# A change to a kernel

A Trainium2 kernel in raw Bass. Each change is traced through the code before it is run; then its result is given, and at the end why.

## The inputs

From the reference program:

~~~python
D_MODEL = 2048
BATCH = 1
SEQ = 256
DEPTH = 1
DEC_BATCH = 8
DEC_SEQ = 1
PAST_LEN = 2048
PAGE_SIZE = 128
F32 = jnp.float32
HEAD_DIM = 128
RET_HEADS = D_MODEL // (2 * HEAD_DIM)
NSA_HEADS = D_MODEL // (2 * HEAD_DIM)
NSA_KV_HEADS = 2
RET_W = RET_HEADS * HEAD_DIM
NSA_W = NSA_HEADS * HEAD_DIM
KV_W = NSA_KV_HEADS * HEAD_DIM
MIX_W = RET_W + NSA_W
RET_CHUNK = 128
RET_ROPE_THETA = 10000.0
ROPE_THETA = 500000.0
ROT_DIM = HEAD_DIM // 4
CMP_BLOCK = 64
SEL_TOPK = 16
WINDOW = 512
WIN_Q_BLOCK = 128
SEL_Q_BLOCK = 64
N_GROUPS = 4
EXPERTS_PER_GROUP = 8
N_EXPERTS = N_GROUPS * EXPERTS_PER_GROUP
EXPERT_TOPK = 2
D_EXPERT = 512
MOE_BLOCK = 128
LN_EPS = 1e-5
GN_EPS = 1e-5
NEG = -1e30
DEEPNORM_ALPHA = (2 * DEPTH) ** 0.25
DEEPNORM_BETA = (8 * DEPTH) ** -0.25
SPLITS = (RET_W, RET_W, RET_W, RET_W, NSA_W, KV_W, KV_W, KV_W, KV_W, KV_W, KV_W, NSA_HEADS * 3)
IN_W = sum(SPLITS)
kernel_name = 'retnet_nsa_hymba_hmoe_deepnorm_step'
~~~

The reference program's inputs, by name, type and shape:

~~~text
x_prompt: float32 [1, 256, 2048]
x_sample: float32 [8, 1, 2048]
cache_cmp_k: float32 [1, 160, 128, 2, 128]
cache_cmp_v: float32 [1, 160, 128, 2, 128]
cache_sel_k: float32 [1, 160, 128, 2, 128]
cache_sel_v: float32 [1, 160, 128, 2, 128]
cache_win_k: float32 [1, 8, 512, 2, 128]
cache_win_v: float32 [1, 8, 512, 2, 128]
state_ret: float32 [1, 8, 8, 128, 128]
page_table: int32 [8, 16]
w_in: float32 [1, 2048, 6680]
w_cmp_k: float32 [1, 64, 128]
w_cmp_v: float32 [1, 64, 128]
ret_gn_g: float32 [1, 1024]
w_o: float32 [1, 2048, 2048]
ln1_g: float32 [1, 2048]
ln1_b: float32 [1, 2048]
w_group: float32 [1, 2048, 4]
b_group: float32 [1, 4]
w_expert: float32 [1, 2048, 32]
b_expert: float32 [1, 32]
w_gate: float32 [1, 32, 2048, 512]
w_up: float32 [1, 32, 2048, 512]
w_down: float32 [1, 32, 512, 2048]
ln2_g: float32 [1, 2048]
ln2_b: float32 [1, 2048]
~~~

## The kernel

This version passes the check below. Parts that the changes do not touch are left out, as marked.

~~~python
from contextlib import ExitStack
import numpy as np
import concourse.bass as bass
from concourse import mybir
F32 = mybir.dt.float32
I32 = mybir.dt.int32
ALU = mybir.AluOpType
F32R = mybir.dt.float32r
ACT = mybir.ActivationFunctionType
AX_X = mybir.AxisListType.X
P = 128
D = 2048
KT = D // P
NP_TOK, NS_TOK = 256, 8
T = NP_TOK + NS_TOK
TOK = ((0, 128), (128, 128), (256, 8))
DH = 128
H = 8
KV = 2
G = H // KV
# ... lines 21 to 25 left out
PAST, PAGE, CB = 2048, 128, 64
NPAGE = PAST // PAGE
NBLK = PAST // CB
WIN = 512
TOPK = 16
NG, EPG, NE, DE = 4, 8, 32, 512
# ... lines 32 to 64 left out
def constants():
    p = np.arange(P)
    log_g = np.log1p(-np.exp2(-5.0 - np.arange(H, dtype=np.float64)))
    rel = p[None, :] - p[:, None]
    dmask = np.concatenate([np.where(rel >= 0, np.exp(np.maximum(rel, 0) * g), 0.0) for g in log_g], 1)
    causal = np.concatenate([np.zeros((P, P)), np.where(p[None] <= p[:, None], 0.0, NEG)], 1)
    cmp_ok = np.concatenate([((np.arange(4)[None] + 1) * CB - 1 <= (p + P * t)[:, None]) for t in (0, 1)], 1)
    places = np.concatenate([np.arange(NP_TOK), np.full(NS_TOK, PAST)])
# ... lines 73 to 78 left out
    prompt = [
        ("ident", np.eye(P)), ("dmask", dmask), ("causal", causal),
# ... lines 81 to 105 left out
    b33 = np.arange(NBLK + 1)
# ... lines 107 to 109 left out
    sample = [
# ... lines 111 to 114 left out
        ("gamma", np.tile(np.exp(log_g)[:, None], (P // H, 1))),
# ... lines 116 to 118 left out
class Counter:
# ... lines 120 to 123 left out
    def leave(self, turns):
        assert self.k == self.per, (self.k, self.per)
# ... lines 126 to 128 left out
    def link(self, ins):
        ins.then_inc(self.sem, 1)
        self.k += 1
        self.eng.wait_ge(self.sem, self.value())
class Memory:
    pass
def view(base, first, *dims):
    v = base[:, first:first + int(np.prod(dims))]
    if len(dims) == 1:
        return v
    names = "abcd"[:len(dims)]
    return v.rearrange(f"p ({' '.join(names)}) -> p {' '.join(names)}", **dict(zip(names, dims)))
class Taker:
    def __init__(self, base, first, end):
        self.base, self.at, self.end = base, first, end
    def __call__(self, *dims):
        v = view(self.base, self.at, *dims)
        self.at += int(np.prod(dims))
        assert self.at <= self.end, (self.at, self.end)
# ... lines 148 to 164 left out
GROUP_COLS = KV_COLS + tuple(NQ + 2 * DH * r for r in range(4)) + tuple(
    c + 2 * DH * r for r in range(4) for c in (RQ, RK, RV, RG))
N_TILES = 2 * len(GROUP_COLS)
Q_TILE, R_TILE = 12, 20
# ... lines 169 to 174 left out
N_UNITS, N_FRONT_UNITS = 32, 9
ND = 8
def phase_f(nc, block, a, o, m, sem):
    arena, ps, ft, cst = m.arena, m.ps, m.xt, m.cst
    _, CP = constants()[0]
    c_ = lambda n, r=P: cst[0:r, CP[n][0]:CP[n][0] + CP[n][1]]
# ... lines 181 to 184 left out
    gath, wsl = take(2, 8, KV * DH), take(2, 8, DH)
    wrep = take(2, DH)
    w_gl, gl_sb = take(KT, 32), take(T)
    tok = take(6, 2, KV * DH)
    cw = take(2, 2, KV * DH)
    kt, ck_t, v_t = take(2, KV, T), take(KV, T), take(2, NP_TOK)
# ... lines 191 to 196 left out
    kc4, vc4 = take(KV, 4), take(KV * DH)
    gates, gate_s = take(2, NGL), take(NGL)
    zero = take(KV * DH)
# ... lines 200 to 202 left out
    s1, o1, o_n = take(2, P), take(2, P), take(2, 2, P)
    k_out = take(H, DH)
    stats, agg, rstd = take(2, 2, 6), take(2, 2, 2), take(2, 2)
    gn_t = take(H)
    page_of, half_of, gather_row, eighth, unit_row = (take(n).bitcast(I32) for n in (2, 8, 8, NS_TOK, 16))
    s_t, rows = m.s_t, m.rows
    names = (
# ... lines 210 to 212 left out
        "r_q r_k r_v r_g r_tr r_kv r_attd r_s r_s1 r_o r_var r_std r_on r_turn r_ft ret_out "
        "gl_wide seq_in seq_ready ct_in s_rows s_rows_in s_kept pooled rows_in rows_ready gath_free wsl_free ")
    S = {n: sem(n) for n in names.split()}
# ... lines 216 to 221 left out
    by_head = lambda g: s_t[:, g].rearrange("p (s h) -> p h s", h=H)
    kv_rows = {SK: lambda kv: kv5[:, 4 + kv], WK: lambda kv: kvw[:, kv], CK: lambda kv: kv5[:, kv],
               CV: lambda kv: kv5[:, 2 + kv], SV: lambda kv: kv5[:, 6 + kv], WV: lambda kv: kvw[:, 2 + kv]}
    m.front = S
    is_rope_r = lambda n: n >= R_TILE and (n - R_TILE) % 8 < 4
    v_reads = [is_rope_r(n) for n in range(N_TILES)]
    @block.sync
    def _(sp):
        for pair, col in enumerate(GROUP_COLS):
            if pair >= FRONT_SLOTS:
                sp.wait_ge(S["tile_done"], 2 * (pair - FRONT_SLOTS) + 2)
            if pair == 1:
                sp.dma_start(cst[:, 0:a["const_p"].shape[1]], a["const_p"]).then_inc(S["consts_in"], 16)
# ... lines 235 to 239 left out
        sp.wait_ge(S["gath_free"], N_UNITS - 1)
        window_in(sp, a, m, 0)
        window_in(sp, a, m, 1)
        sp.wait_ge(S["wsl_free"], N_UNITS // 2 - 1)
        window_in(sp, a, m, 4)
    @block.gpsimd
    def _(pool):
# ... lines 247 to 254 left out
        for u in range(N_UNITS):
            kind, rows8, g = u // 16, u // 2 % 8, u % 2
            if u == N_FRONT_UNITS + 2:
                for s in range(NS_TOK):
# ... lines 259 to 261 left out
            if g == 0:
                if u >= 4:
                    pool.wait_ge(S["wsl_free"], u // 2 - 1)
                pool.dma_start(wsl[:, u // 2 % 2], a[("w_cmp_k", "w_cmp_v")[kind]][rows8 * 8:rows8 * 8 + 8, :]
# ... lines 266 to 269 left out
            pool.indirect_dma_start(
                out=gath[:, g].rearrange("p a b -> p (a b)"), out_offset=None,
                in_=a[("cmp_k", "cmp_v")[kind]].rearrange("r (a c) -> (r a) c", a=2),
                in_offset=bass.IndirectOffsetOnAxis(ap=unit_row[:, at:at + 1], axis=0),
            ).then_inc(gathered[g], 16)
        pool.wait_ge(S["n_out"], H)
# ... lines 276 to 279 left out
        for b in (2, 3):
            pool.wait_ge(S["tile_done"], N_TILES - 8 + 2 * b)
# ... lines 282 to 286 left out
    def _(act):
# ... lines 288 to 299 left out
        def take_tile(n):
# ... lines 301 to 304 left out
            elif n < 6:
                A.copy(ck_t[:, n % 2], bank).then_inc(S["a_free"], 1)
            elif n < Q_TILE:
# ... lines 308 to 311 left out
            elif n < R_TILE:
# ... lines 313 to 316 left out
            else:
                r, j = (n - R_TILE) // 8, (n - R_TILE) % 8
# ... lines 319 to 324 left out
                elif j in (6, 7):
# ... lines 326 to 344 left out
        for n in range(N_TILES + 3):
# ... lines 346 to 349 left out
            if n == 13:
                act.dma_start(gn_t, a["gn_g"].rearrange("a (h d) -> d (a h)", h=H), allow_slow_non_contiguous=True).then_inc(S["gn_in"], 16)
# ... lines 352 to 361 left out
            if n == 10:
                act.wait_ge(S["c4_ready"], 1)
                A.copy(kc4, ps[:, 4, 0:8].rearrange("p (k b) -> p k b", k=KV))
# ... lines 365 to 368 left out
            if n == 13:
                act.wait_ge(S["gl_fold"], 1)
                A.activation(gates, ps[:, 5, 0:64].rearrange("p (t c) -> p t c", t=2)[:, :, 0:NGL], ACT.Sigmoid)
                A.activation(gate_s[0:NS_TOK], ps[0:NS_TOK, 5, 64:64 + NGL], ACT.Sigmoid).then_inc(S["gates_in"], 1)
                act.wait_ge(S["gates_in"], 1)
                act.dma_start(m.ps_g, gate_s[0:NS_TOK]).then_inc(S["gate_out"], 16)
# ... lines 375 to 378 left out
            if Q_TILE + 3 <= n < R_TILE + 3:
                act.wait_ge(S["n_pt"], n - Q_TILE - 2)
                A.copy(prob_t[:, 0:512], ps[:, 4, :]).then_inc(S["a_pt"], 1)
            if n >= R_TILE + 5 and (n - R_TILE) % 8 in (5, 6):
                retained(2 * ((n - R_TILE) // 8) + (n - R_TILE) % 8 - 5)
            if n == N_TILES - 1:
                act.wait_ge(S["r_s1"], H)
                act.dma_start(o["p_ret"].rearrange("a b h d e -> d (a b h) e"), k_out).then_inc(S["ret_out"], 16)
            if n < N_TILES and not v_reads[n]:
                take_tile(n)
            if Q_TILE + 1 <= n < R_TILE + 1:
                exps(n - Q_TILE - 1)
            if Q_TILE + 3 <= n < R_TILE + 3:
                i = n - Q_TILE - 3
                act.wait_ge(S["n_o"], i + 1)
                A.copy(ft[:, H + i, 0:NP_TOK], ps[:, 7, 0:NP_TOK]).then_inc(S["n_out"], 1)
            if n >= R_TILE + 6:
                r, j = (n - R_TILE) // 8, (n - R_TILE) % 8
# ... lines 397 to 405 left out
    def _(v):
        done = m.dve = Counter(v, m.dve_done)
# ... lines 408 to 416 left out
        def rope_full(n):
            r, j = (n - R_TILE) // 8, (n - R_TILE) % 8
# ... lines 419 to 430 left out
        def peaks(i):
            u = i % 2
            v.wait_ge(S["n_s"], i + 1)
            v.scalar_tensor_tensor(prob1[:, u], ps[:, 2, :].rearrange("p (b k) -> p b k", b=2), SCALE,
                                   causal.unsqueeze(1).broadcast_to([P, 2, 256]), ALU.mult, ALU.add)
            v.scalar_tensor_tensor(prob0[:, u], ps[:, 3, 0:256].rearrange("p (b k) -> p b k", b=2), SCALE,
                                   causal[:, P:256].unsqueeze(1).broadcast_to([P, 2, P]), ALU.mult, ALU.add)
            done.link(v.scalar_tensor_tensor(probc[:, u], ps[:, 3, 256:264].rearrange("p (t k) -> p t k", t=2), SCALE,
                                             c_("cmp_add").rearrange("p (t k) -> p t k", t=2), ALU.mult, ALU.add))
            v.tensor_reduce(mx[:, u, 1, 0:2], prob1[:, u], AX_X, ALU.max)
            v.tensor_reduce(mx[:, u, 0, 0:2], prob0[:, u], AX_X, ALU.max)
            done.link(v.tensor_reduce(mx[:, u, :, 2:3], probc[:, u].unsqueeze(2), AX_X, ALU.max))
            v.tensor_scalar(nm[:, u], mx[:, u], -1.0, None, ALU.mult).then_inc(S["n_max"], 1)
        def shares(i):
            u, kv, g = i % 2, i // G, i % G
            v.wait_ge(S["n_exp"], i + 1)
            if i == 0:
                v.wait_ge(S["gates_in"], 1)
            v.tensor_tensor(probc[:, u], probc[:, u], c_("cmp_ok").rearrange("p (t k) -> p t k", t=2), ALU.mult)
            done.link(v.reciprocal(rc[:, u], sm[:, u]))
            gate0 = g * 3 + kv * 12
            v.tensor_tensor(rc[:, u, :, 0:2], rc[:, u, :, 0:2], gates[:, :, gate0 + 1:gate0 + 3], ALU.mult)
            done.link(v.tensor_tensor(rc[:, u, :, 2:3], rc[:, u, :, 2:3], gates[:, :, gate0:gate0 + 1], ALU.mult))
            v.tensor_tensor(probc[:, u], probc[:, u], rc[:, u, :, 2:3].broadcast_to([P, 2, 4]), ALU.mult)
            v.tensor_tensor(prob0[:, u], prob0[:, u], rc[:, u, 0, 0:2].unsqueeze(2).broadcast_to([P, 2, P]), ALU.mult)
            done.link(v.tensor_tensor(prob1[:, u], prob1[:, u], rc[:, u, 1, 0:2].unsqueeze(2).broadcast_to([P, 2, 256]), ALU.mult))
            v.sem_inc(S["n_prob"], 1)
        def masked(h):
            v.wait_ge(S["r_tr"], h + 1)
            v.tensor_tensor(att[:, h % 2], ps[:, 4 + h % 2, 0:256].rearrange("p (c i) -> p c i", c=2),
                            c_("dmask")[:, h * P:(h + 1) * P].unsqueeze(1).broadcast_to([P, 2, P]), ALU.mult).then_inc(S["r_attd"], 1)
        def states(h):
            v.wait_ge(S["r_s"], h + 1)
            done.link(v.tensor_copy(s1[:, h % 2], ps[:, 6, 0:P]))
            v.scalar_tensor_tensor(k_out[:, h], s1[:, h % 2], c_("c_dec")[:, h:h + 1], ps[:, 6, P:2 * P], ALU.mult, ALU.add
                                   ).then_inc(S["r_s1"], 1)
        def normed(h):
            u = h % 2
            v.wait_ge(S["r_o"], h + 1)
            bank = ps[:, 4 + u]
            done.link(v.tensor_copy(o1[:, u], bank[:, P:2 * P]))
            v.bn_stats(stats[:, u, 0], bank[:, 0:P])
            done.link(v.scalar_tensor_tensor(o1[:, u], bank[:, 2 * P:3 * P], c_("q_dec")[:, h:h + 1], o1[:, u], ALU.mult, ALU.add))
# ... lines 474 to 479 stand in the diff
            v.tensor_scalar(o_n[:, u, 1], o1[:, u], agg[:, u, 1, 0:1], rstd[:, u, 1:2], ALU.subtract, ALU.mult).then_inc(S["r_on"], 1)
        def gated(h):
            v.wait_ge(S["r_turn"], h + 1)
            v.wait_ge(S["a_free"], sum(not f for f in v_reads[0:R_TILE + 8 * (h // 2) + 6 + h % 2 + 1]))
# ... lines 484 to 496 stand in the diff
            v.sem_inc(S["gath_free"], 1)
            if g:
                v.sem_inc(S["wsl_free"], 1)
        v.wait_ge(S["rows_in"], 48)
        pages = page_of.unsqueeze(2).broadcast_to([P, 2, 4])
        done.link(v.tensor_scalar(gather_row.rearrange("p (g q) -> p g q", g=2), pages, 8, None, ALU.mult))
        done.link(v.tensor_tensor(gather_row, gather_row, half_of, ALU.add))
        by_eight = unit_row.rearrange("p (r a) -> p r a", a=2)
        v.tensor_scalar(by_eight[:, :, 0], gather_row, 2, None, ALU.mult)
        v.tensor_scalar(by_eight[:, :, 1], gather_row, 2, 1, ALU.mult, ALU.add).then_inc(S["rows_ready"], 1)
        done.link(v.memset(m.pooled, 0.0))
        v.wait_ge(S["consts_in"], 16)
        v.wait_ge(S["wrep_in"], 64)
        pooled = 0
        for n in range(N_TILES + 3):
            if n == R_TILE:
                v.wait_ge(S["gn_in"], 16)
                v.wait_ge(S["seq_in"], 16 * (1 + NS_TOK))
# ... lines 515 to 519 left out
            if Q_TILE + 1 <= n < R_TILE + 1:
                i = n - Q_TILE - 1
                rope_low(q_t[:, i % 3], Q_TILE + i, by_head(G_Q)[:, i]).then_inc(S["n_roped"], 1)
            if Q_TILE + 2 <= n < R_TILE + 2:
                shares(n - Q_TILE - 2)
            if Q_TILE + 3 <= n < R_TILE + 3:
# ... lines 526 to 528 left out
            if n == 9:
                v.wait_ge(S["tok_in"], 4)
                for k in (0, 1):
                    last = v.tensor_tensor(
                        cw[:, k].rearrange("p t (k d) -> p (t k) d", d=DH),
                        tok[:, 2 + k].rearrange("p t (k d) -> p (t k) d", d=DH),
                        wrep[:, k].unsqueeze(1).broadcast_to([P, 2 * KV, DH]), ALU.mult)
                last.then_inc(S["cw_ready"], 1)
            r, j = (n - R_TILE) // 8, (n - R_TILE) % 8
            late = n >= R_TILE + 5
# ... lines 539 to 541 left out
                masked(2 * r + 1)
            if n < N_TILES and v_reads[n]:
                rope_full(n)
            if late and j == 5:
                states(2 * r)
            if late and j == 6:
                normed(2 * r)
                states(2 * r + 1)
            if late and j == 7:
                normed(2 * r + 1)
                gated(2 * r)
            if late and j == 0:
# ... lines 554 to 564 stand in the diff
        def half(n, part):
            if part == 0 and n >= 2:
                name = "v_free" if v_reads[n - 2] else "a_free"
                pe.wait_ge(S[name], sum(f == v_reads[n - 2] for f in v_reads[0:n - 1]))
            if n == 0:
                pe.wait_ge(loaded[part], 16)
            slot = n // 2 % FRONT_SLOTS
            if n % 2 == 0:
                pe.wait_ge(w_full[slot][part], 16 * (n // 2 // FRONT_SLOTS + 1))
            cols = slice(n % 2 * DH, n % 2 * DH + DH)
            for k in range(8 * part, 8 * part + 8):
                last = pe.matmul(ps[:, n % 2, 0:T], ring[:, slot, k, cols], x[:, k, :],
# ... lines 577 to 631 left out
        def pair_tiles(h):
            u = h % 2
            pe.wait_ge(S["a_free"], sum(not f for f in v_reads[0:R_TILE + 8 * (h // 2) + 4 + u + 1]))
            pe.wait_ge(S["r_q"], h + 1)
            pe.wait_ge(S["r_k"], h + 1)
            if h < 2:
                pe.wait_ge(S["n_out"], H)
# ... lines 639 to 664 left out
        def turn_out(h):
# ... lines 666 to 668 left out
            for t in (0, 1):
                last = pe.transpose(ps[:, 7, t * P:(t + 1) * P], o_n[:, h % 2, t], ident)
# ... lines 671 to 678 left out
        def fold_logits():
# ... lines 680 to 682 left out
            pe.matmul(ps[0:NS_TOK, 5, 64:64 + NGL], gl_sb[:, 256:T], c_("fold"), start=True, stop=True).then_inc(S["gl_fold"], 1)
        def compress():
            pe.wait_ge(S["cw_ready"], 1)
            for t in (0, 1):
                for kv in range(KV):
# ... lines 688 to 693 left out
        def sample_rows():
            pe.wait_ge(S["a_free"], sum(not f for f in v_reads))
            pe.wait_ge(S["r_kv"], H)
# ... lines 697 to 699 left out
        for n in range(N_TILES + 3):
            last_tile = n >= N_TILES
            r, j = (n - R_TILE) // 8, (n - R_TILE) % 8
            late = n >= R_TILE + 5
# ... lines 704 to 718 left out
            if Q_TILE + 3 <= n < R_TILE + 3:
# ... lines 720 to 736 left out
            if Q_TILE + 1 <= n < R_TILE + 1:
                scores(n - Q_TILE - 1)
            if Q_TILE + 3 <= n < R_TILE + 3:
# ... lines 740 to 744 left out
def pages_in(pool, a, m, i):
    name, b = (("sel_k", i) if i < NS_TOK else ("sel_v", i - NS_TOK))
    pool.indirect_dma_start(out=m.pages[i % 4].rearrange("p a b -> p (a b)"), out_offset=None, in_=a[name],
                            in_offset=bass.IndirectOffsetOnAxis(ap=m.seq_row[:, b:b + 1], axis=0)).then_inc(m.page_full[i % 4], 16)
def window_in(sp, a, m, i):
    name, b = (("win_k", i) if i < NS_TOK else ("win_v", i - NS_TOK))
    sp.dma_start(m.windows[:, i % N_WIN, :], a[name][b].rearrange("(p j) c -> p (j c)", j=4)).then_inc(m.win_full[i % N_WIN], 16)
def phase_s(nc, block, a, o, m, sem):
    arena, ps, xt, ident, tr = m.arena, m.ps, m.xt, m.cst[:, 0:P], m.s_t
    (_, CP), (_, CS), _ = constants()
    s_ = lambda n, r=P: m.ct[0:r, CS[n][0]:CS[n][0] + CS[n][1]]
    pages, windows = m.pages, m.windows
    w = Taker(arena, 4096, 8192)
# ... lines 758 to 767 stand in the diff
    score, selrow = w(NBLK + 1), w(NBLK + 1)
    mx, nm, sums, rc = (w(2, 2) for _ in range(4))
    m32 = w(32)
    cm, cn, csum, crc = (w(1) for _ in range(4))
    stats, agg, std = w(6), w(2), w(1)
# ... lines 773 to 784 stand in the diff
        "s_in s_kqv s_st_new s_st_o s_osum s_or s_var s_std s_gated s_ft s_ftin s_q s_kct s_kct_in s_c s_cexp s_cmax s_cprob "
        "s_imp s_rank s_selb s_turned s_keys s_scored s_peak s_mxt s_top s_back s_nm s_exp s_tot s_prob s_pt s_pt_a s_pt_v "
        "s_vst s_out_a s_out_v s_ot s_fin s_cpout ")
    S = {n: sem(n) for n in names.split()}
    st_in, st_out = [sem(f"s_st_in{n}") for n in range(3)], [sem(f"s_st_out{n}") for n in range(3)]
    units = lambda t, u, f: t[:, :, 64 * f + ND * u:64 * f + ND * (u + 1), :].rearrange("s h d e -> (s h) (d e)")
    N_IN, KEPT = 128, 32
    front = m.front
    @block.sync
    def _(sp):
        def state_in(u):
            for f in (0, 1):
                sp.dma_start(s_old[u % 3][64 * f:64 * f + 64].rearrange("p d e -> p (d e)"), units(a["state"], u, f)
                             ).then_inc(st_in[u % 3], 16)
        sp.wait_ge(front["tile_done"], N_TILES)
        state_in(0)
        state_in(1)
        state_in(2)
        sp.wait_ge(front["gath_free"], N_UNITS)
# ... lines 804 to 820 stand in the diff
        project_in(sp, a, m, 0)
        for b in (6, 7):
            sp.wait_ge(S["s_vst"], b - 5)
            window_in(sp, a, m, NS_TOK + b)
        sp.wait_ge(S["s_scored"], 2 * NS_TOK)
        for n in range(1, N_EARLY):
            project_in(sp, a, m, n)
        sp.wait_ge(front["kv_out"], 160)
        sp.wait_ge(front["win_moved"], 32)
    @block.gpsimd
    def _(pool):
        pool.wait_ge(front["gate_out"], 16)
        pool.dma_start(gate[0:64, :], m.ps_g.rearrange("s (h t) -> (s h) t", t=3)).then_inc(S["s_in"], 16)
        pool.dma_start(gnr[0:64, :], a["gn_rows"]).then_inc(S["s_in"], 16)
        pool.wait_ge(front["s_kept"], KEPT)
        for h in (0, 1):
            pool.dma_start(v_new[0:4, h, 0, :], m.kv5_d[4 * h:4 * h + 4, 6:8, :].rearrange("s x d -> s (x d)")).then_inc(S["s_in"], 16)
            pool.dma_start(v_new[0:4, h, 1, :], m.kvw_d[4 * h:4 * h + 4, 2:4, :].rearrange("s x d -> s (x d)")).then_inc(S["s_in"], 16)
            pool.dma_start(gate2[:, h, :], m.ps_g[4 * h:4 * h + 4, :].rearrange("s (h t) -> (s h) t", t=3).unsqueeze(0).broadcast_to([4, 32, 3])
                          ).then_inc(S["s_in"], 16)
# ... lines 841 to 852 left out
    def _(act):
# ... lines 854 to 858 left out
        def turned_probs(h):
            act.wait_ge(S["s_pt"], h + 1)
            A.copy(pt[:, h], ps[:, h, :].rearrange("p (j r) -> p j r", j=4)).then_inc(S["s_pt_a"], 1)
        def keep_out(q):
            act.wait_ge(S["s_vst"], 2 * q + 2)
            A.copy(outs[:, 2 * q:2 * q + 2, :], ps[:, 4 + q, :].rearrange("p (b d) -> p b d", b=2)).then_inc(S["s_out_a"], 1)
        for i in range(2 * NS_TOK):
            if i >= 2:
                act.wait_ge(S["s_scored"], i - 1)
            for c in range(5):
                n = 5 * i + c
# ... lines 870 to 876 stand in the diff
                act.wait_ge(S["s_cmax"], 1)
                A.activation(prob_c[0:64, :], prob_c[0:64, :], ACT.Exp, bias=cn[0:64], accum_out=csum[0:64]).then_inc(S["s_cexp"], 1)
            if i == 11:
                exps(0)
            if i == 14:
# ... lines 882 to 893 stand in the diff
        act.wait_ge(S["s_ftin"], 1)
    @block.vector
    def _(v):
        done = m.dve
        def state(u):
            s, wide = s_old[u % 3], lambda row: row[:, ND * u:ND * (u + 1)].unsqueeze(2).broadcast_to([P, ND, DH])
            done.link(v.tensor_tensor(prod, v_row.unsqueeze(1).broadcast_to([P, ND, DH]), wide(k_row), ALU.mult))
# ... lines 901 to 913 stand in the diff
                                   SCALE, sel[:, h].unsqueeze(1).broadcast_to([P, 4, P]), ALU.mult, ALU.add)
            done.link(v.tensor_scalar(probw[:, h, 0:P], ps[:, 2 + 2 * h, 0:P], SCALE, None, ALU.mult))
            done.link(v.memset(probw[0:32, h, 0:1], NEG))
            v.tensor_reduce(mx[:, h, 0:1], prob[:, h, :], AX_X, ALU.max)
            v.tensor_reduce(mx[:, h, 1:2], probw[:, h, :], AX_X, ALU.max).then_inc(S["s_peak"], 1)
        def top(h):
            v.wait_ge(S["s_mxt"], h + 1)
            done.link(v.tensor_reduce(m32[0:2, :], ps[0:2, 3, 0:P].rearrange("p (c r) -> p r c", c=4), AX_X, ALU.max))
            v.tensor_copy(m_row[0:2, :].rearrange("p (c r) -> p c r", c=4), m32[0:2, :].unsqueeze(1).broadcast_to([2, 4, 32])
                          ).then_inc(S["s_top"], 1)
        def negated(h):
            v.wait_ge(S["s_back"], h + 1)
            v.tensor_scalar(nm[:, h, :], ps[:, 3, 404:406], -1.0, None, ALU.mult).then_inc(S["s_nm"], 1)
        def shares(h):
            v.wait_ge(S["s_tot"], h + 1)
            done.link(v.reciprocal(rc[:, h, :], ps[:, 3, 408:410]))
            done.link(v.tensor_tensor(rc[:, h, :], rc[:, h, :], gate2[:, h, 1:3], ALU.mult))
            v.tensor_scalar(prob[:, h, :], prob[:, h, :], rc[:, h, 0:1], None, ALU.mult)
            v.tensor_scalar(probw[:, h, :], probw[:, h, :], rc[:, h, 1:2], None, ALU.mult).then_inc(S["s_prob"], 1)
        def turned_probs(h):
            v.wait_ge(S["s_pt"], h + 1)
            v.tensor_copy(pt_w[:, h, :], ps[:, 3, 0:P])
            v.tensor_copy(pt_n[0:4, h].rearrange("p a r -> p (a r)"), ps[0:4, 3, 128:192])
            v.tensor_copy(pt_c[:, h, :], ps[:, 3, 192:256]).then_inc(S["s_pt_v"], 1)
        def keep_out(q):
# ... lines 939 to 945 stand in the diff
        for kv in range(KV):
            v.tensor_copy(q_kv[:, kv].rearrange("p (s k g) -> p s k g", s=NS_TOK, k=KV)[:, :, kv, :], qs[:, :, kv, :])
        for h in (0, 1):
            for kv in range(KV):
                last = v.tensor_copy(q_own[:, 256 * h:256 * h + 288].rearrange("p (b x) -> p b x", b=4)[:, :, 36 * kv:36 * kv + 4],
                                     qs[:, 4 * h:4 * h + 4, kv, :])
        last.then_inc(S["s_q"], 1)
        v.tensor_tensor(halves, ident[:, 0:64], ident[:, 64:P], ALU.add)
        v.wait_ge(S["s_kqv"], 1)
        v.tensor_copy(k_row, ps[:, 4, 0:64])
        v.tensor_copy(q_row, ps[:, 4, 64:P])
        done.link(v.tensor_copy(v_row, ps[:, 4, P:2 * P]))
# ... lines 958 to 964 stand in the diff
        done.link(v.scalar_tensor_tensor(pc, ps[0:64, 3, 0:256].rearrange("p (s b) -> p s b", s=NS_TOK), SCALE,
                                         own_add.broadcast_to([64, 8, NBLK]), ALU.mult, ALU.add))
        done.link(v.tensor_reduce(cm[0:64], prob_c[0:64, :], AX_X, ALU.max))
        v.tensor_scalar(cn[0:64], cm[0:64], -1.0, None, ALU.mult).then_inc(S["s_cmax"], 1)
# ... lines 969 to 975 stand in the diff
        done.link(v.tensor_tensor(pc, pc, own.broadcast_to([64, 8, NBLK]), ALU.mult))
# ... lines 977 to 982 stand in the diff
        v.memset(score[0:16, 0:1], -NEG)
        done.link(v.memset(score[0:16, NBLK - 1:NBLK + 1], -NEG))
        other = score[0:16, :].unsqueeze(1).broadcast_to([16, NBLK + 1, NBLK + 1])
        mine = score[0:16, :].unsqueeze(2).broadcast_to([16, NBLK + 1, NBLK + 1])
        v.tensor_tensor(cmpt[0:16], other, mine, ALU.is_gt)
        done.link(v.tensor_tensor(eqt[0:16], other, mine, ALU.is_equal))
        done.link(v.tensor_tensor(eqt[0:16], eqt[0:16], s_("earlier", 16).rearrange("p (a b) -> p a b", a=NBLK + 1), ALU.mult))
# ... lines 990 to 1024 stand in the diff
        id64 = ident[0:64, 0:64]
        def turns(i):
            b, kv = i // 2, i % 2
            for c in range(5):
                n = 5 * i + c
                if c == 0 and kv == 0:
                    pe.wait_ge(m.page_full[b % 4], 16 * (b // 4 + 1))
                if c == 4 and kv == 0:
                    pe.wait_ge(m.win_full[b % N_WIN], 16 * (b // N_WIN + 1))
                if n >= 3:
                    pe.wait_ge(S["s_keys"], n - 2)
                elif n == 2:
                    pe.wait_ge(front["r_ft"], H)
                for j in range(4):
                    rows = pages[b % 4][:, 4 * c + j, :] if c < 4 else windows[:, b % N_WIN, j * KV * DH:(j + 1) * KV * DH]
# ... lines 1040 to 1061 left out
        def turn_probs(h):
# ... lines 1063 to 1068 left out
            pe.transpose(ps[:, 3, 192:256], prob_c[0:64, h * P:(h + 1) * P], id64).then_inc(S["s_pt"], 1)
        def values(b):
            h, u, i = b // 4, b % 4, NS_TOK + b
            cols = slice((b % 2) * 256, (b % 2) * 256 + 256)
            if b == 0:
                pe.wait_ge(S["s_keys"], 10 * NS_TOK)
# ... lines 1075 to 1086 left out
            pe.matmul(out[0], pt_c[:, h, 32 * h:32 * h + 32], m.pooled[:, 1, h, :], start=False, stop=True).then_inc(S["s_vst"], 1)
        def fold(q):
            pe.wait_ge(S["s_out_v" if q % 2 else "s_out_a"], q // 2 + 1)
            for b in (2 * q, 2 * q + 1):
                for kv in range(KV):
# ... lines 1092 to 1101 left out
        for i in range(2 * NS_TOK + 1):
            if i < 2 * NS_TOK:
                turns(i)
            if i == 0:
                pe.wait_ge(front["pooled"], 1)
                for g in (0, 1):
                    for kv in range(KV):
                        last = pe.transpose(ps[:, 1, kv * 256 + g * P:kv * 256 + (g + 1) * P], m.pooled[:, 0, g, kv * DH:(kv + 1) * DH], ident)
                last.then_inc(S["s_kct"], 1)
            if i == 1:
# ... lines 1112 to 1115 left out
                for kv in range(KV):
                    pe.matmul(ps[0:64, 3, 0:256], q_kv[:, kv, :], kct[:, kv, :], start=(kv == 0), stop=(kv == 1))
                for h in (0, 1):
                    for br, new in ((0, [sk[:, 4 + kv, 4 * h:4 * h + 4] for kv in range(KV)]), (1, [wk[:, kv, 4 * h:4 * h + 4] for kv in range(KV)])):
                        at = 256 + 8 * h + 4 * br
                        for kv in range(KV):
                            last = pe.matmul(ps[0:32, 3, at:at + 4], q_kv[:, kv, 32 * h:32 * h + 32], new[kv], start=(kv == 0), stop=(kv == 1))
# ... lines 1123 to 1132 left out
                                     start=True, stop=True)
                last.then_inc(S["s_selb"], 1)
            if i == 10:
                turn_peaks(0)
            if i == 11:
                turn_back(0)
            if i == 12:
                totals(0)
            if i == 14:
                turn_probs(0)
        turn_peaks(1)
# ... lines 1144 to 1162 stand in the diff
def project_in(sp, a, m, n):
    slot = PLACE[n]
    sp.dma_start(view(m.arena, slot * SLOT, KT, P), a["w_o"].rearrange("(k p) n -> p k n", p=P)[:, :, n * P:(n + 1) * P]
                 ).then_inc(m.full[slot], 16)
def phase_m(nc, a, o, m, sem):
    arena, ps, xt = m.arena, m.ps, m.xt
    _, _, (cr, CR) = constants()
    r_ = lambda n, r=P: m.cr[0:r, CR[n][0]:CR[n][0] + CR[n][1]]
    ident = r_("ident")
    ring = view(arena, 0, NSLOT, SLOT)
    h = view(arena, H0, 3, D)
    ht = view(arena, LN0, KT, T)
    sums_y = view(arena, LN0, 2, D)
    w_r = view(arena, WR0, KT, NG + NE)
# ... lines 1177 to 1196 left out
    keys, above, wide, place = sm(NE), sm(NE), sm(NE), sm(NE)
# ... lines 1198 to 1206 left out
    versus, stepped = view(ye, 0, NE, NE), view(ye, 0, len(STEPS), NE)
    ge, listed = view(ye, 0, NOVER, NE), view(ye, NOVER * NE, NE - N_FIRST, NE)
    at_block, in_block, prod = view(ye, 1536, 3, NE), view(ye, 1632, 3, NE), view(ye, 1728, 2, 3, NE)
# ... lines 1210 to 1215 left out
    S = {n: sem(n) for n in names.split()}
# ... lines 1217 to 1240 left out
    assert all(last_use[s] < final_first for s in own)
# ... lines 1242 to 1244 left out
    shares, total, less, spread_of = ends(2, 8), ends(2, 4), ends(2), ends(2)
# ... lines 1246 to 1255 left out
    assert NB % 4 == 2 and ends_position[final] and ends_position[final - 1]
# ... lines 1257 to 1266 left out
    with nc.Block() as block:
# ... lines 1268 to 1271 left out
        def _(sp):
# ... lines 1273 to 1279 left out
            def weight_pair(s, eid, i, landed):
                both = view(arena, s * SLOT, 2 * SLOT)
# ... lines 1282 to 1288 left out
            for e in range(NE):
# ... lines 1290 to 1294 left out
                for i in range(6):
# ... lines 1296 to 1300 left out
                    elif in_two(6 * e + i):
# ... lines 1302 to 1326 left out
            for c in range(4):
                sp.dma_start(o["y_s"].rearrange("a b d -> (a b) d")[:, c * CHUNK:(c + 1) * CHUNK], acc_s[BS * c:BS * c + NS_TOK, :]
# ... lines 1329 to 1342 left out
        def _(act):
# ... lines 1344 to 1354 left out
            for n in range(KT):
# ... lines 1356 to 1359 left out
                A.copy(in_order(2, NS_TOK)[:, eight, :], ps[0:NS_TOK, 2 + n % 2, 2 * P:3 * P].rearrange("p (q k) -> p q k", k=KT)).then_inc(S["c_rows_in"], 1)
# ... lines 1361 to 1405 left out
            for b in range(NB):
# ... lines 1407 to 1422 left out
                elif b < final:
# ... lines 1424 to 1428 left out
            A.activation(shares[:, 0, 4:5], r_("eps"), ACT.Sqrt)
            def totals(t):
# ... lines 1431 to 1436 left out
                A.activation(shares[:, t, 0:4], total[:, t, :], ACT.Copy, scale=-1.0 / D, accum_out=less[:, t:t + 1]).then_inc(S["f_less"], 1)
# ... lines 1438 to 1457 left out
        def _(v):
# ... lines 1459 to 1506 left out
            def first_max(out, vals, top, desc, n):
                done.link(v.tensor_reduce(top, vals, AX_X, ALU.max))
                done.link(v.tensor_tensor(out, vals, b3(top, n), ALU.is_equal))
                done.link(v.tensor_tensor(out, out, desc.unsqueeze(1).broadcast_to([P, 3, n]), ALU.mult))
                done.link(v.tensor_reduce(tm, out, AX_X, ALU.max))
# ... lines 1512 to 1518 left out
            for t in range(3):
                last = v.tensor_reduce(sel[:, t], el[:, t].rearrange("p g e -> p e g"), AX_X, ALU.add)
            done.link(last)
            done.link(v.tensor_reduce(em, sel, AX_X, ALU.max))
            v.tensor_tensor(sel, sel, b3(em, EPG), ALU.subtract).then_inc(S["c_sub"], 1)
            v.wait_ge(S["c_exp"], 2)
            v.tensor_reduce(gs, pg, AX_X, ALU.add)
            done.link(v.tensor_reduce(es, sel, AX_X, ALU.add))
# ... lines 1527 to 1538 left out
            flat = lambda t: t.rearrange("p t g e -> p t (g e)")
            done.link(v.tensor_tensor(both, flat(e12[0]), flat(e12[1]), ALU.add))
# ... lines 1541 to 1548 left out
            for k in (0, 1):
                last = v.tensor_tensor(prod[:, k], flat(e12[k]), r_("experts").unsqueeze(1).broadcast_to([P, 3, NE]), ALU.mult)
            done.link(last)
            done.link(v.tensor_reduce(eid, prod, AX_X, ALU.add))
# ... lines 1553 to 1558 left out
                def link(ins, name):
                    if over is None:
                        done.link(ins)
                    else:
                        ins.then_inc(S[name], 1)
                        v.wait_ge(S[name], over + 1)
# ... lines 1565 to 1579 left out
            for k in (0, 1):
                last = v.tensor_tensor(prod[:, k], flat(e12[k]), before, ALU.mult)
            done.link(last)
            done.link(v.tensor_reduce(rank, prod, AX_X, ALU.add))
# ... lines 1584 to 1590 left out
            done.link(v.tensor_reduce(above, versus, AX_X, ALU.add))
            v.tensor_scalar(wide, above, float(N_WIDE), None, ALU.is_lt)
# ... lines 1593 to 1595 left out
            done.link(v.tensor_reduce(place, stepped.rearrange("p n e -> p e n"), AX_X, ALU.add))
# ... lines 1597 to 1599 left out
            done.link(v.scalar_tensor_tensor(in_block, wide.unsqueeze(1).broadcast_to([P, 3, NE]), -float(BS), before, ALU.mult, ALU.add))
            for k in (0, 1):
                last = v.tensor_tensor(prod[:, k], flat(e12[k]), at_block, ALU.mult)
            done.link(last)
            done.link(v.tensor_reduce(code, prod, AX_X, ALU.add))
            for k in (0, 1):
                last = v.tensor_tensor(prod[:, k], flat(e12[k]), in_block, ALU.mult)
            done.link(last)
            done.link(v.tensor_reduce(rank, prod, AX_X, ALU.add))
# ... lines 1609 to 1654 left out
            done.link(v.tensor_reduce(order_f[0:1], listed[0:1], AX_X, ALU.add))
            v.tensor_copy(m.order[0:1], order_f[0:1]).then_inc(S["c_order"], 1)
            select(code, N_FIRST * BS, N_FIRST * BS, P - N_FIRST * BS)
            done.link(v.scalar_tensor_tensor(above, wide, -float(BS), counts, ALU.mult, ALU.add))
# ... lines 1659 to 1668 left out
            for k in (0, 1):
                last = v.tensor_tensor(prod[:, k], flat(e12[k]), nb.unsqueeze(1).broadcast_to([P, 3, NE]), ALU.mult)
            done.link(last)
            done.link(v.tensor_reduce(ovb, prod, AX_X, ALU.add))
# ... lines 1673 to 1677 left out
            done.link(v.tensor_reduce(over_f[0:1, 0:NOVER], ge[0:1], AX_X, ALU.add))
# ... lines 1679 to 1683 left out
            done.link(v.tensor_reduce(same_32, ident.rearrange("p (a r) -> p r a", a=4), AX_X, ALU.add))
# ... lines 1685 to 1702 left out
            for b in range(NB):
# ... lines 1704 to 1712 left out
                elif b % 4 == 0 and b:
# ... lines 1714 to 2009 left out
def trunk(nc, a, o):
    with ExitStack() as ctx:
        m = Memory()
        keep_t = ctx.enter_context(nc.sbuf_tensor("keep", [P, KEEP], F32))
        m.arena = ctx.enter_context(nc.sbuf_tensor("arena", [P, END], F32))
        m.ps = ctx.enter_context(nc.psum_tensor("ps", [P, 8, 512], F32))
# ... lines 2016 to 2019 left out
        m.xt = view(m.arena, XT0, KT, T)
        m.pooled = view(m.arena, KVC, 2, 2, KV * DH)
        m.cst = view(m.arena, CONST, MISC - CONST)
        m.small = Taker(m.arena, MISC, XT0)
        m.s_t, m.rows = m.small(7, 64), m.small(4, DH)
        m.seq_row = m.small(NS_TOK).bitcast(I32)
        m.ps_g = dram("sample_gates", (NS_TOK, NGL))
        m.pages = [view(m.arena, at, NPAGE, KV * DH) for at in (24576, 28672, 8192, 0)]
        m.windows = view(m.arena, 16512, N_WIN, 2 * WIN)
# ... lines 2029 to 2032 left out
        m.kv5_d = dram("sample_kv", (NS_TOK, 8, DH))
        m.kvw_d = dram("sample_kvw", (NS_TOK, 4, DH))
# ... lines 2035 to 2038 left out
        m.dve_done, m.act_done = sem("dve_done"), sem("act_done")
# ... lines 2040 to 2053 left out
_NAMES = ["y_p", "y_s", "p_ck", "p_cv", "p_sk", "p_sv", "p_wk", "p_wv", "p_ret",
          "s_ck", "s_cv", "s_sk", "s_sv", "s_wk", "s_wv", "s_ret"]
def host_layout(i):
# ... lines 2057 to 2059 left out
    x = np.concatenate([i["x_prompt"].reshape(NP_TOK, D), i["x_sample"].reshape(NS_TOK, D)], 0)
# ... lines 2061 to 2064 left out
    return {
        "x": x, "tok_id": (np.arange(P)[:, None] + P * np.arange(3)[None]).astype(np.int32), "x_t": tiles(f(x.T)), "const_p": cp, "const_s": cs, "const_r": cr, "half_of": half,
        "eighth_of": np.tile(p % 8, (1, NS_TOK)).astype(np.int32),
# ... lines 2068 to 2070 left out
        "cmp_k": i["cache_cmp_k"].reshape(-1, 16 * KV * DH), "cmp_v": i["cache_cmp_v"].reshape(-1, 16 * KV * DH),
        "sel_k": i["cache_sel_k"].reshape(-1, 16 * KV * DH), "sel_v": i["cache_sel_v"].reshape(-1, 16 * KV * DH),
        "win_k": i["cache_win_k"][0].reshape(NS_TOK, WIN, KV * DH), "win_v": i["cache_win_v"][0].reshape(NS_TOK, WIN, KV * DH),
        "state": i["state_ret"][0], "gn_g": i["ret_gn_g"], "gn_rows": f(np.broadcast_to(i["ret_gn_g"].reshape(1, H, DH), (8, H, DH)).reshape(64, DH)),
# ... lines 2075 to 2079 left out
def kernel(**inputs):
# ... lines 2081 to 2084 left out
    a = {k: nc.dram_tensor(f"in_{k}", v.shape, mybir.dt.from_np(v.dtype), kind="ExternalInput").ap()
         for k, v in arrays.items()}
    o = {n: nc.dram_tensor(f"out_{n}", s, F32, kind="ExternalOutput").ap() for n, s in zip(_NAMES, _OUTS)}
# ... lines 2088 to 2090 left out
~~~

## The check

Each version is built for the chip and then run in the instruction-level simulator with its race detector on. The run must end, and the outputs must be finite and agree with the reference within bounds. A version can fail by a data race, a semaphore race, a deadlock, NaN or inf, wrong values, a read of memory that it has not written, or a refusal by the build. The simulator fills memory that was never written with NaN and refuses most reads of bytes that still belong to an earlier tile. The race detector takes semaphore waits and drains, with what follows from them, as order. Queue order serves between TensorE's matmuls and transposes, except in the row-tile case below; on another engine it does not order a compute instruction's write after an earlier compute instruction's read, whatever the distance. It also counts as data races, when nothing orders them, two engines on one PSUM bank and 32-partition quadrant, reads included; two matmuls from different row tiles of one tiling mode into one bank and quadrant; and two Pool instructions in which different Q7 cores both read or both write the same 16 partitions, the cores being counted from each operand's start partition. A wait on an engine's compute instruction covers its earlier compute instructions. Most reads of SBUF or PSUM bytes last written under another tensor's name are refused, padding included.

## Change 1, to the kernel above

~~~diff
--- before.py
+++ after.py
@@ -474,6 +474,8 @@
             done.link(v.bn_stats(stats[:, u, 1], o1[:, u]))
             v.bn_aggr(agg[:, u, 0], stats[:, u, 0])
             v.bn_aggr(agg[:, u, 1], stats[:, u, 1]).then_inc(S["r_var"], 1)
+            if h == H - 1:
+                pool_product(N_UNITS - 1)
             v.wait_ge(S["r_std"], h + 1)
             done.link(v.reciprocal(rstd[:, u], rstd[:, u]))
             v.tensor_scalar(o_n[:, u, 0], bank[:, 0:P], agg[:, u, 0, 0:1], rstd[:, u, 0:1], ALU.subtract, ALU.mult)
@@ -484,13 +486,19 @@
             v.scalar_tensor_tensor(ft[:, h, 0:NP_TOK], ps[:, 7, 0:NP_TOK], gn_t[:, h:h + 1], rg_t[:, h % 2], ALU.mult, ALU.mult
                                    ).then_inc(S["r_ft"], 1)
         def pool_unit(u):
-            kind, g = u // 16, u % 2
+            pool_product(u)
+            pool_sum(u)
+        def pool_product(u):
+            g = u % 2
             if g == 0:
                 v.wait_ge(wsl_in[u // 2 % 2], 16 * (u // 4 + 1))
             v.wait_ge(gathered[g], 16 * (u // 2 + 1))
             rows = gath[:, g]
             x4 = rows.rearrange("p j (k d) -> p j k d", k=KV)
             done.link(v.tensor_tensor(x4, x4, wsl[:, u // 2 % 2].unsqueeze(2).broadcast_to([P, 8, KV, DH]), ALU.mult))
+        def pool_sum(u):
+            kind, g = u // 16, u % 2
+            rows = gath[:, g]
             for w in (4, 2, 1):
                 done.link(v.tensor_tensor(rows[:, 0:w], rows[:, 0:w], rows[:, w:2 * w], ALU.add))
             done.link(v.tensor_tensor(m.pooled[:, kind, g], m.pooled[:, kind, g], rows[:, 0], ALU.add))
@@ -554,11 +562,12 @@
                 gated(2 * r - 1)
             if Q_TILE + 1 <= n < R_TILE + 1:
                 peaks(n - Q_TILE - 1)
-            units = 1 if 3 <= n < 3 + N_FRONT_UNITS or R_TILE < n < N_TILES and j not in (5, 6) else 0
+            units = 1 if 3 <= n < 3 + N_FRONT_UNITS or R_TILE < n < N_TILES - 1 and j not in (5, 6) else 0
             for _ in range(units):
                 pool_unit(pooled)
                 pooled += 1
-        assert pooled == N_UNITS
+        assert pooled == N_UNITS - 1
+        pool_sum(pooled)
         v.sem_inc(S["pooled"], 1)
     @block.tensor
     def _(pe):
@@ -758,10 +767,13 @@
     s_old, prod = [w(ND, DH) for _ in range(3)], w(ND, DH)
     w = Taker(arena, 12288, 16512)
     k_row, q_row, v_row = w(64), w(64), w(DH)
-    o_part, o_sum, halves = w(DH), w(DH), w(64)
+    o_sum, halves = w(DH), w(64)
+    o_wide = view(m.cst, CP["dmask"][0], ND, DH)
     pt0 = w(1536)
     prob, probw, prob_c = w(2, CHUNK + 4), w(2, P + 4), w(256)
+    q_own = w(2 * 256 + 32)
     w = Taker(arena, 22656, 24576)
+    q_kv = w(KV, 64)
     v_new = w(2, 2, KV * DH)
     osum, o_n, gnr, rgn = w(DH), w(DH), w(DH), w(DH)
     gate, gate2 = w(3), w(2, 3)
@@ -773,12 +785,11 @@
     w = Taker(arena, 32768, KVC)
     keys_t = w(2, 5, CHUNK)
     outs = w(NS_TOK, KV * DH)
-    q_own, q_kv = w(2 * 256 + 32), w(KV, 64)
     m_row, sel = w(P), w(2, P)
     pt = view(pt0, 0, 2, 4, P)
     pt_w, pt_n, pt_c = view(pt0, 1024, 2, P), view(pt0, 1280, 2, 2, 32), view(pt0, 1408, 2, 64)
     flat = outs.rearrange("p a b -> p (a b)")
-    cmpt, kct, imp8 = view(flat, 0, NBLK + 1, NBLK + 1), view(flat, 1100, KV, KV * P), view(flat, 1620, 256)
+    cmpt, kct, imp8 = view(flat, 0, NBLK + 1, NBLK + 1), view(flat, 0, KV, KV * P), view(flat, 1620, 256)
     eqt = view(pt0, 0, NBLK + 1, NBLK + 1)
     own_q = lambda b, kv: q_own[:, 64 * b + 32 * kv:64 * b + 32 * kv + 32]
     names = (
@@ -804,17 +815,22 @@
         sp.wait_ge(front["wsl_free"], N_UNITS // 2)
         for b in (2, 3, 5):
             window_in(sp, a, m, b)
+        def state_out(u):
+            sp.wait_ge(S["s_st_new"], u + 1)
+            for f in (0, 1):
+                sp.dma_start(units(o["s_ret"][0], u, f), s_old[u % 3][64 * f:64 * f + 64].rearrange("p d e -> p (d e)")
+                             ).then_inc(st_out[u % 3], 16)
         for b in range(NS_TOK):
-            sp.wait_ge(S["s_st_new"], b + 1)
-            for f in (0, 1):
-                sp.dma_start(units(o["s_ret"][0], b, f), s_old[b % 3][64 * f:64 * f + 64].rearrange("p d e -> p (d e)")
-                             ).then_inc(st_out[b % 3], 16)
+            if b < NS_TOK - 2:
+                state_out(b)
             if 1 <= b < NS_TOK - 2:
                 sp.wait_ge(st_out[(b - 1) % 3], 32 * ((b - 1) // 3 + 1))
                 sp.wait_ge(S["s_st_o"], b)
                 state_in(b + 2)
             sp.wait_ge(S["s_turned"], 10 * (b + 1))
             window_in(sp, a, m, b + N_WIN)
+        state_out(6)
+        state_out(7)
         for n in range(3):
             sp.wait_ge(st_out[n], 32 * len(range(n, NS_TOK, 3)))
         sp.wait_ge(S["s_st_o"], NS_TOK)
@@ -870,7 +886,6 @@
                 act.wait_ge(S["s_turned"], n + 1)
                 A.copy(keys_t[:, i % 2, c], ps[:, 5 + n % 3, :]).then_inc(S["s_keys"], 1)
             if i == 0:
-                act.wait_ge(front["ret_out"], 16)
                 act.wait_ge(S["s_kct"], 1)
                 A.copy(kct.rearrange("p a b -> p (a b)"), ps[:, 1, :]).then_inc(S["s_kct_in"], 1)
             if i == 2:
@@ -882,12 +897,12 @@
                 turned_probs(0)
         exps(1)
         keep_out(0)
+        turned_probs(1)
         act.wait_ge(S["s_var"], 1)
         A.activation(std[0:64, :], agg[0:64, 1:2], ACT.Sqrt, bias=m.cst[0:64, CP["eps"][0]:CP["eps"][0] + 1]).then_inc(S["s_std"], 1)
-        turned_probs(1)
+        keep_out(2)
         act.wait_ge(S["s_ft"], 1)
         A.copy(xt[:, 0:H, NP_TOK:T], ps[:, 2, 256:320].rearrange("p (s h) -> p h s", h=H)).then_inc(S["s_ftin"], 1)
-        keep_out(2)
         act.wait_ge(S["s_ot"], 1)
         A.copy(xt[:, H:2 * H, NP_TOK:T], ps[:, 0, 0:64].rearrange("p (s h) -> p h s", h=H)).then_inc(S["s_fin"], 1)
         act.wait_ge(S["s_fin"], 1)
@@ -901,13 +916,12 @@
             v.wait_ge(st_in[u % 3], 32 * (u // 3 + 1))
             v.scalar_tensor_tensor(s, s, s_("gamma"), prod, ALU.mult, ALU.add).then_inc(S["s_st_new"], 1)
             v.wait_ge(S["s_st_new"], u + 1)
-            v.tensor_tensor(prod, s, wide(q_row), ALU.mult).then_inc(S["s_st_o"], 1)
+            v.tensor_tensor(prod if u else o_wide, s, wide(q_row), ALU.mult).then_inc(S["s_st_o"], 1)
             v.wait_ge(S["s_st_o"], u + 1)
-            done.link(v.tensor_reduce(o_part if u else o_sum, prod.rearrange("p d e -> p e d"), AX_X, ALU.add))
+            if u:
+                done.link(v.tensor_tensor(o_wide, o_wide, prod, ALU.add))
             if u == ND - 1:
-                v.tensor_tensor(o_sum, o_sum, o_part, ALU.add).then_inc(S["s_osum"], 1)
-            elif u:
-                done.link(v.tensor_tensor(o_sum, o_sum, o_part, ALU.add))
+                v.tensor_reduce(o_sum, o_wide.rearrange("p d e -> p e d"), AX_X, ALU.add).then_inc(S["s_osum"], 1)
         def peaks(h):
             v.wait_ge(S["s_scored"], 8 * h + 8)
             v.scalar_tensor_tensor(prob[:, h, 0:CHUNK].rearrange("p (j k) -> p j k", j=4), ps[:, h, :].rearrange("p (j k) -> p j k", j=4),
@@ -939,7 +953,6 @@
             v.wait_ge(S["s_vst"], 2 * q + 2)
             v.tensor_copy(outs[:, 2 * q:2 * q + 2, :], ps[:, 4 + q, :].rearrange("p (b d) -> p b d", b=2)).then_inc(S["s_out_v"], 1)
         v.wait_ge(front["r_ft"], H)
-        v.wait_ge(front["ret_out"], 16)
         v.memset(q_own, 0.0)
         done.link(v.memset(q_kv, 0.0))
         qs = tr[:, G_Q, :].rearrange("p (s k g) -> p s k g", s=NS_TOK, k=KV)
@@ -958,7 +971,6 @@
         v.memset(prob[:, :, CHUNK:CHUNK + 4], NEG)
         done.link(v.memset(probw[:, :, P:P + 4], NEG))
         v.wait_ge(front["ct_in"], 16)
-        v.wait_ge(S["s_in"], N_IN)
         v.wait_ge(S["s_c"], 1)
         own_add, own = s_("own_add", 64).unsqueeze(2), s_("own", 64).unsqueeze(2)
         pc = prob_c[0:64, :].rearrange("p (s b) -> p s b", s=NS_TOK)
@@ -969,7 +981,6 @@
         for h in (0, 1):
             v.scalar_tensor_tensor(prob[0:32, h, CHUNK:CHUNK + 4], ps[0:32, 3, 256 + 8 * h:260 + 8 * h], SCALE, s_("mine", 32)[:, 0:4], ALU.mult, ALU.add)
             v.scalar_tensor_tensor(probw[0:32, h, P:P + 4], ps[0:32, 3, 260 + 8 * h:264 + 8 * h], SCALE, s_("mine", 32)[:, 4:8], ALU.mult, ALU.add)
-        v.tensor_tensor(rgn[0:64, :], gnr[0:64, :], m.rows[0:64, 1, :], ALU.mult)
         state(0)
         v.wait_ge(S["s_cexp"], 1)
         done.link(v.reciprocal(crc[0:64], csum[0:64]))
@@ -977,6 +988,8 @@
         v.tensor_scalar(prob_c[0:64, :], prob_c[0:64, :], crc[0:64], None, ALU.mult).then_inc(S["s_cprob"], 1)
         state(1)
         v.wait_ge(S["s_imp"], 1)
+        v.wait_ge(S["s_in"], N_IN)
+        v.wait_ge(front["ret_out"], 16)
         v.tensor_scalar(prob_c[0:64, :], prob_c[0:64, :], gate[0:64, 0:1], None, ALU.mult)
         done.link(v.tensor_copy(imp8[0:16, :], ps[0:16, 3, 0:256]))
         done.link(v.tensor_reduce(score[0:16, 0:NBLK], imp8[0:16, :].rearrange("p (s b) -> p b s", s=NS_TOK), AX_X, ALU.add))
@@ -990,35 +1003,36 @@
         done.link(v.tensor_tensor(cmpt[0:16], cmpt[0:16], eqt[0:16], ALU.add))
         done.link(v.tensor_reduce(selrow[0:16, :], cmpt[0:16], AX_X, ALU.add))
         v.tensor_scalar(selrow[0:16, :], selrow[0:16, :], float(TOPK), None, ALU.is_lt).then_inc(S["s_rank"], 1)
+        v.tensor_tensor(rgn[0:64, :], gnr[0:64, :], m.rows[0:64, 1, :], ALU.mult)
         state(2)
         v.wait_ge(S["s_selb"], 1)
         for h in (0, 1):
             last = v.tensor_scalar(sel[:, h].rearrange("p (b r) -> p b r", r=4),
                                    ps[:, 3, 336 + 33 * h:368 + 33 * h].unsqueeze(2).broadcast_to([P, NBLK, 4]), 1.0, -NEG, ALU.subtract, ALU.mult)
         done.link(last)
+        peaks(0)
         state(3)
-        peaks(0)
-        state(4)
         top(0)
         negated(0)
+        state(4)
+        shares(0)
         state(5)
-        shares(0)
-        state(6)
         turned_probs(0)
-        state(7)
         peaks(1)
         top(1)
         negated(1)
+        state(6)
+        shares(1)
+        turned_probs(1)
+        state(7)
+        keep_out(1)
         v.wait_ge(S["s_or"], 1)
         done.link(v.bn_stats(stats[0:64, :], ps[0:64, 2, 0:DH]))
         v.bn_aggr(agg[0:64, :], stats[0:64, :]).then_inc(S["s_var"], 1)
-        shares(1)
         v.wait_ge(S["s_std"], 1)
         done.link(v.reciprocal(std[0:64, :], std[0:64, :]))
         done.link(v.tensor_scalar(o_n[0:64, :], ps[0:64, 2, 0:DH], agg[0:64, 0:1], std[0:64, :], ALU.subtract, ALU.mult))
         v.tensor_tensor(o_n[0:64, :], o_n[0:64, :], rgn[0:64, :], ALU.mult).then_inc(S["s_gated"], 1)
-        turned_probs(1)
-        keep_out(1)
         keep_out(3)
     @block.tensor
     def _(pe):
@@ -1144,19 +1158,19 @@
         values(0)
         turn_back(1)
         values(1)
-        pe.wait_ge(S["s_osum"], 1)
-        pe.matmul(ps[0:64, 2, 0:DH], halves, o_sum, start=True, stop=True).then_inc(S["s_or"], 1)
         totals(1)
         values(2)
         turn_probs(1)
         values(3)
-        pe.wait_ge(S["s_gated"], 1)
-        pe.transpose(ps[:, 2, 256:320], o_n[0:64, :], id64).then_inc(S["s_ft"], 1)
         values(4)
         fold(0)
+        pe.wait_ge(S["s_osum"], 1)
+        pe.matmul(ps[0:64, 2, 0:DH], halves, o_sum, start=True, stop=True).then_inc(S["s_or"], 1)
         values(5)
         fold(1)
         values(6)
+        pe.wait_ge(S["s_gated"], 1)
+        pe.transpose(ps[:, 2, 256:320], o_n[0:64, :], id64).then_inc(S["s_ft"], 1)
         values(7)
         fold(2)
         fold(3).then_inc(S["s_ot"], 1)
~~~

### Trace

1. The hunks in order.
- `normed`: for h = H-1 it calls `pool_product(N_UNITS - 1)` between the `r_var` increment and the `r_std` wait.
- `pool_unit` splits into product (waits `wsl_in`, `gathered`) and sum (increments `gath_free`, `wsl_free`).
- Loop: `units` stops one trip early, and `pool_sum(pooled)` follows the loop.
- `phase_s` layout: `o_part` goes; `o_wide` lies over `dmask` in `m.cst`; `q_own` moves to 12288.., `q_kv` to 22656..; `kct` moves to `flat` 0.
- sync: `state_out`, with units 6 and 7 after the window loop.
- scalar: the `ret_out` wait goes; `turned_probs(1)` and `keep_out(2)` come earlier.
- vector: state sums in `o_wide`; `ret_out` and `s_in` waits, `rgn` and the states move.
- tensor: the `s_or` matmul and the `s_ft` transpose come later.

2. Unit count. `Q_TILE, R_TILE = 12, 20`, and sixteen column pairs follow R_TILE, so N_TILES = 52. Trips n = 3..11 give 9 units. Trips n = 21..50 are 30, less eight with j of 5 or 6, which gives 22. The total is 31, so `assert pooled == N_UNITS - 1` holds. Unit 30 runs whole at n = 48. Does `normed(7)` come after it? `normed(2 * r + 1)` with r = 3, j = 7 is n = 51. Yes, so the product of unit 31 finds wsl pair 15 already awaited by unit 30, and waits `gathered[1]` for 256.

3. Can that gather be stuck behind vector? It refills `gath[:, 1]`, freed by unit 29, and no later vector step is needed. `pool_sum(31)` then brings `gath_free` to 32 and `wsl_free` to 16, both after the additions. Sync's `N_UNITS - 1` wait still stands for unit 30, whose half windows 0 and 1 take. The helpers are defined before the loop calls `normed`.

4. Space. First taker: 64+64+128+128+64 = 448, plus 1536, 1032, 264, 256 and 544 = 4080 against 4224. Second: 128+1024+512+9+66+16+32+4+9 = 1800 against 1920. The third shrinks.

5. Who held the new bytes? `q_own` is 15824..16368, over the front's `x`. Vector writes it after `v.wait_ge(front["r_ft"], H)`; gated(7) needs `r_turn`, from TensorE work after all tile matmuls, so `x` is read out. `halves` already went into that region under the same wait. `q_kv` at 22656 appears to fall on `wrep`, which vector read at n = 9 with many linked waits since. Later small tiles shift by 128 columns; `gate` moves to 24320. The base of `take` is left out, but pool's page loads into 24576.. come before the gate DMA on the same queue.

6. `kct` and `cmpt` now share `flat` 0. Is `kct` still read when vector writes `cmpt`? TensorE reads it at i = 1, before `s_c`. Vector passes `v.wait_ge(S["s_c"], 1)` and `s_imp` first. That closes the overlap.

7. Does ScalarE still need `ret_out`? `kct` is now columns 37888..38400 of the arena, and `keys_t[:, 1]` is 35328..37888. `k_out` sits near the end of the front taker, whose exact addresses are left out. `keys_t[:, 0]` was written before the old wait. The old `kct` at 38988..39500 was behind it, and `q_own` at 39936.. behind vector's own `ret_out` wait. The bytes vector now writes in that upper range (`imp8`, `m_row`, `sel`, and `outs` in `keep_out(3)`) come after the moved `v.wait_ge(front["ret_out"], 16)`. Nothing printed places `k_out` below 38400, though nothing excludes it either.

8. `o_wide`. `dmask` is H * P = 1024 columns, and ND * DH = 1024. Its only printed reader is `masked`, on vector, finished long before with waits between. `eps` is another entry. Where `m.ct` lies is left out. State 0 writes all of `o_wide` before state 1 adds.

9. State arithmetic. For u = 0 the product goes straight to `o_wide`; for u = 1..7 `prod` is awaited through `s_st_o`, then added under `done.link`, so the next write of `prod` is ordered. At u = 7 the linked add precedes the reduce over d into `o_sum`, which increments `s_osum`. The sum over units and d is the same up to rounding. `project_in(0)` still follows `s_st_o` 8, as before.

10. Deadlock, sync against vector. state(3) now follows peaks(0), which waits `s_scored` 8. TensorE gets there with windows 0..4, loaded beforehand. Windows 6 and 7 are issued at b = 0 and b = 1, which need only states 0 and 1. state(4) needs `state_in(4)` at b = 2, after state 2 and `s_turned` 20. state(6) needs b = 4, and state(7) needs b = 5, where `state_out(5)` needs only state(5), placed before peaks(1). Windows 12 and 13 no longer wait for states 6 and 7, which now follow `negated(1)`. state(6) stands behind `turn_back(1)`, after values(0), which uses window 8, issued at b = 2.

11. Deadlock, TensorE tail. `turn_probs(1)` needs `shares(1)`, behind state(6). values(4) needs `turned_probs(1)` from both engines; vector's precedes state(7), and ScalarE's now precedes the `s_var` wait. fold(0) needs `keep_out(0)`. The `s_or` matmul needs state(7). fold(1) needs vector's `keep_out(1)`, which stands before the `s_or` wait and needs `s_vst` 4. `keep_out(2)` needs values(5), which precedes the `s_gated` wait. Window 14 for values(6) needs state_out(7), satisfied by state(7). values(7) and `keep_out(3)` close the chain.

12. PSUM. Bank 2 takes the `s_or` matmul after peaks(0) was read; vector reads it while TensorE runs values(5) and values(6) on banks 6 and 7 and fold(1). Fold's output is left out, but ScalarE collects the final result from bank 0. The transpose into bank 2 waits `s_gated`. Bank 3 writes still follow `s_peak`, `s_top`, `s_exp` and `s_prob`. The Trainium skill states that two engines on one bank and quadrant collide, reads included; no such pair appears here.

13. Moved `s_in`. The first uses, `gate` in the `prob_c` scaling and `gnr` in `rgn`, both come after the new wait; `gate2` is later still.

14. Weighing. No fault was found on the printed lines. The riskiest new access is ScalarE's `kct` write without `ret_out`; the `s_kct` wait orders it after TensorE's use of front results, and only an unseen address could spoil it. `o_wide` over `dmask` is next, closed by `masked` being its last printed reader. The forecast is a pass.

Verdict before the run: it passes the check (chance of passing: 80 in 100).

### Result

The version failed with a data race.

~~~text
RaceCondition: Single-core race (core 0)
WRITE(arena) without proper synchronization with prior op READ(arena) which is DVE instruction #650, but this WRITE is only synchronized with DVE instructions through #649. The current op is SDMA packets on HWDGE queue of SP (qSPDynamicHW) engines 0,1,2,3,4,5,6,7,8,9,10,11,12,13,14,15 (#104 on engine 0).
Prior Instruction I-3685 : DVE TensorTensor wait:S[s_st_o]>=8 out=[dt.float32@arena_set+42160:[[52040, 128], [1, 1024]]] in=[dt.float32@arena_set+42160:[[52040, 128], [1, 1024]], dt.float32@arena_set+7168:[[52040, 128], [1, 1024]]] op=AluOpType.add  update:S[dve_done]++1
Current Instruction I-3231 :  SP DMACopy wait:S[s_scored]>=16 out=[dt.float32@arena_set+6144:[[52040, 128], [128, 16], [1, 128]]] in=[dt.float32@in_w_o_set+128:[[2048, 128], [262144, 16], [1, 128]]] queue=qSPDynamicHW mode=Copy oob_is_err=True cce_op=AluOpType.bypass single_packet=False ant_dge_precooked=True  update:S[full3]+=16
~~~

## Trying a fix

The message sets the `project_in` load of w_o columns 128.. (n = 1, `full3`), which writes arena 6144..8192, against DVE #650, the u = 7 add that reads `prod` at 7168..8192. The load is ordered only through #649. `s_st_o` 8 ends the product that writes `prod`, not the add that reads it. Before the change, `s_vst` 2 also covered that read: values(1) follows `turn_back(1)`, which waits on vector's `top(1)`, and all of state(7) stood before it. The change moved state(7) behind `negated(1)` and `shares(1)`, so `s_vst` 2 no longer implies it, and `s_scored` 16 does not either. Sync needs an increment after the linked add. `s_osum` is one, and waiting there, after windows 14 and 15 are issued, keeps the new order.

~~~diff
--- before.py
+++ after.py
@@ -840,4 +840,5 @@
             window_in(sp, a, m, NS_TOK + b)
         sp.wait_ge(S["s_scored"], 2 * NS_TOK)
+        sp.wait_ge(S["s_osum"], 1)
         for n in range(1, N_EARLY):
             project_in(sp, a, m, n)
~~~

The reduce that raises `s_osum` follows the linked u = 7 add, so the load cannot reach `prod` early. No deadlock follows: state(7) needs only state 7 loaded at b = 5 and TensorE up to `turn_probs(1)`, and windows 14 and 15 are issued before the wait. The other early slots rest on left-out lines, as does `m.ct` beside `o_wide`. A second fault hidden there is the main risk; a pass is likelier. Chance of passing: 82 in 100.

The patched version passed the check.

The run confirms that a wait on `s_osum` before the `project_in` loop orders the loads after the last read of `prod`; the patched version was not run on a chip. The patch cures the fault and gives up only the overlap of those loads with the add and the final reduce. That `turn_back(1)` waits on vector's `top(1)` is a guess at left-out lines, which the cause states as fact.

## Why change 1 failed

The deciding rule is the check's, shown by the message: a wait covers an engine's instructions only through the one waited on. In the kernel before the change the `s_st_o` wait had the same gap, since its `tensor_reduce` read `prod` after the same increment. What protected it was the place of `state(7)` before `peaks(1)`, as sync's `s_vst` waits stand behind TensorE work that likely needs vector's later steps.

On a chip the hazard is real, since the Trainium skill's overview page calls unsynchronised concurrent access one. Sync's `st_out` waits may delay the DMA past the add in practice; not run.

The trace in hindsight. Step 9 went wrong, though its sentence "`project_in(0)` still follows `s_st_o` 8, as before." is true: it passed over `project_in(1)`, the write in the message, and took that wait as enough without asking which instruction raises `s_st_o`. The step's "so the next write of `prod` is ordered" holds only for vector's own writes; after `state(7)` the next write is sync's overwrite of those columns, which the link does not order.

Step 10 followed the move of `state(7)` behind `peaks(1)` for deadlock alone. It did not ask which orders had hung on its old place. The taker from 4096 to 8192, the slot write in `view(m.arena, slot * SLOT, KT, P)` (2048 columns; if slots are that long, slots 2 and 3 lie over the taker and slot 3 over `prod`) and the order of the sync waits were enough to raise the question. `PLACE` is left out, so the exact slot is known only from the message. Step 14's "No fault was found" rested on these two steps.

To carry over. When a block moves later on its engine, list the semaphores after its old place that other engines wait on, and for each buffer it reads last find the next write of those bytes by a DMA or another engine. Check that a wait, or an order that follows from waits, covers that last read and not only an instruction before it.
